# A change to a kernel

A Trainium2 kernel in Tile. Each change is traced through the code before it is run; then its result is given, and at the end why.

## The inputs

From the reference program:

~~~python
D_MODEL = 1024
BATCH = 1
SEQ = 2048
DEPTH = 1
D_MIX = D_MODEL
HEAD_DIM = 64
ATTN_WIDTH = D_MIX // 2
ATTN_HEADS = ATTN_WIDTH // HEAD_DIM
CONV_DIM = D_MIX - ATTN_WIDTH
CONV_GROUPS = 8
CONV_K = 3
D_FF = 2816
BLOCK_Q = 128
EPS = 1e-6
N_MOD = 6
IN_SPLITS = (ATTN_WIDTH, 2 * ATTN_WIDTH, 3 * ATTN_WIDTH, 3 * ATTN_WIDTH + ATTN_HEADS,
             3 * ATTN_WIDTH + ATTN_HEADS + CONV_DIM, 3 * ATTN_WIDTH + ATTN_HEADS + 2 * CONV_DIM)
D_IN = 3 * ATTN_WIDTH + ATTN_HEADS + 3 * CONV_DIM
kernel_name = "hymba_fox_shortconv_convffn_adaln"
_drawn_inputs = setup_inputs
def setup_inputs(seed: int = 0) -> dict:
    key = jax.random.key(seed)
    ks = jax.random.split(key, 16)
    f32 = jnp.float32
    nrm = lambda k, shape, std: jax.random.normal(k, shape, f32) * std
    return {
        "x": nrm(ks[0], (BATCH, SEQ, D_MODEL), 1.0),
        "c": nrm(ks[1], (BATCH, D_MODEL), 1.0),
        "w_ada": nrm(ks[2], (DEPTH, D_MODEL, N_MOD * D_MODEL), 0.5 * D_MODEL ** -0.5),
        "b_ada": nrm(ks[3], (DEPTH, N_MOD * D_MODEL), 0.02),
        "norm1_g": 1.0 + nrm(ks[4], (DEPTH, D_MODEL), 0.02),
        "w_in": nrm(ks[5], (DEPTH, D_MODEL, D_IN), D_MODEL ** -0.5),
        "b_forget": jax.random.uniform(ks[6], (DEPTH, ATTN_HEADS), f32, 1.0, 4.0),
        "q_norm_g": 1.0 + nrm(ks[7], (DEPTH, HEAD_DIM), 0.02),
        "k_norm_g": 1.0 + nrm(ks[8], (DEPTH, HEAD_DIM), 0.02),
        "conv_mix_w": nrm(ks[9], (DEPTH, CONV_K, CONV_DIM), CONV_K ** -0.5),
        "w_out": nrm(ks[10], (DEPTH, D_MIX, D_MODEL), D_MIX ** -0.5),
        "norm2_g": 1.0 + nrm(ks[11], (DEPTH, D_MODEL), 0.02),
        "w_up": nrm(ks[12], (DEPTH, D_MODEL, 2 * D_FF), D_MODEL ** -0.5),
        "ffn_conv_w": nrm(ks[13], (DEPTH, CONV_K, 2 * D_FF), CONV_K ** -0.5),
        "w_down": nrm(ks[14], (DEPTH, D_FF, D_MODEL), D_FF ** -0.5),
    }
def setup_inputs(seed=0):
    import zlib
    import numpy as np
    out = dict(_drawn_inputs(seed))
    spreads = {}
    factors = {'norm1_g': 6.038,
     'q_norm_g': 200.0,
     'k_norm_g': 200.0,
     'norm2_g': 63.172,
     'b_forget': 57.136}
    for name, (base, spread) in spreads.items():
        noise = np.random.default_rng([zlib.crc32(name.encode()), seed]).standard_normal(out[name].shape)
        drawn = base * np.exp(spread * noise) if base else spread * noise
        out[name] = __import__('jax').numpy.asarray(drawn.astype(out[name].dtype))
    for name, factor in factors.items():
        out[name] = (out[name] * factor).astype(out[name].dtype)
    return out
~~~

## The kernel

This version passes the check below. Parts that the changes do not touch are left out, as marked.

~~~python
from contextlib import ExitStack
from itertools import chain
import concourse.bass as bass
import concourse.tile as tile
from concourse import mybir
from concourse.masks import make_identity
from concourse._compat import with_exitstack
F32 = mybir.dt.float32
F32R = mybir.dt.float32r
F16 = mybir.dt.float16
BF16 = mybir.dt.bfloat16
I32 = mybir.dt.int32
AF = mybir.ActivationFunctionType
ALU = mybir.AluOpType
AX = mybir.AxisListType
PSUM = bass.MemoryType.PSUM
DRAM = bass.MemoryType.DRAM
P = 128
S = 2048
D = 1024
H = 8
DH = 64
AW = 512
CD = 512
DFF = 2816
# ... lines 26 to 31 stand in the diff
WU = (NT + 1) * P
WB = 9
LEAD = 1
GROUP = 2
MID = 7
HS = 1.0
LINES = 528
NTEMP = 7
@with_exitstack
def kernel_body(
    ctx: ExitStack,
    tc: tile.TileContext,
    x: bass.AP,
    c: bass.AP,
    w_ada: bass.AP,
    b_ada: bass.AP,
    norm1_g: bass.AP,
    w_in: bass.AP,
# ... lines 50 to 57 left out
    w_down: bass.AP,
    out: bass.AP,
):
    nc = tc.nc
    V, A, G, T = nc.vector, nc.scalar, nc.gpsimd, nc.tensor
    x, c, out = x[0], c[0:1], out[0]
    w_ada, b_ada, w_in, w_out, w_up, w_down = w_ada[0], b_ada[0:1], w_in[0], w_out[0], w_up[0], w_down[0]
    b_forget, ffn_conv_w, conv_mix_w = b_forget[0:1], ffn_conv_w[0], conv_mix_w[0]
    const = ctx.enter_context(tc.tile_pool(name="const", bufs=1))
    edge = ctx.enter_context(tc.tile_pool(name="edge", bufs=1, side="right"))
    edge.tile([P, 120], F32, name="edge")
    dram = ctx.enter_context(tc.tile_pool(name="dram", bufs=1, space=DRAM))
    q_hi = dram.tile([P, 4, S], F16, name="q_hi")
    q_lo = dram.tile([P, 4, S], F16, name="q_lo")
    k_hi = dram.tile([P, 4, S], F16, name="k_hi")
    k_lo = dram.tile([P, 4, S], F16, name="k_lo")
    v_sc = dram.tile([S, AW], F32, name="v_sc")
    v16_sc = dram.tile([4, S, 2, P], F16, name="v16_sc")
    nf_sc = dram.tile([H, S], F32, name="nf_sc")
# ... lines 77 to 83 stand in the diff
    V.tensor_copy(ident_b, ident)
    ones = const.tile([P, P], F32, name="ones")
    V.memset(ones, 1.0)
    maskb = const.tile([P, P], BF16, name="maskb")
    V.memset(maskb, 0.0)
    G.affine_select(out=maskb, in_=maskb, pattern=[[-1, P]], compare_op=ALU.is_ge, fill=NEG, base=0, channel_multiplier=1)
    cst = const.tile([P, P], F32, name="cst")
    g2n = const.tile([P, KD], F32, name="g2n")
    fcw = const.tile([P, 132], F32, name="fcw")
    a1 = const.tile([P, KD], F32, name="a1")
    sh1 = const.tile([P, KD], F32, name="sh1")
    a2 = const.tile([P, KD], F32, name="a2")
    sh2 = const.tile([P, KD], F32, name="sh2")
    cact = const.tile([P, KD], F32, name="cact")
    gq = const.tile([P, 2], F32, name="gq")
    qk = cst[:, 96:102]
    rg = cst[:, 104:112]
    gates = const.tile([P, 2 * D], F32, name="gates")
    halo = const.tile([P, 2 * NPAIR, 2], F32, name="halo")
    G.memset(halo, 0.0)
# ... lines 104 to 108 left out
    def rsqrt_steps(pool, v, n, tag):
# ... lines 110 to 112 left out
        yield V.tensor_scalar(b, v.bitcast(I32), 1, None, op0=ALU.logical_shift_right)
        yield V.tensor_scalar(y.bitcast(I32), b, -1.0, 1597463007.0, op0=ALU.mult, op1=ALU.add)
        yield V.tensor_scalar(v, v, -0.5, None, op0=ALU.mult)
        for it in range(3):
            yield V.tensor_tensor(t, y, y, op=ALU.mult)
            yield V.tensor_tensor(t, t, v, op=ALU.mult)
            yield V.scalar_tensor_tensor(v if it == 2 else y, t, 1.5, y, op0=ALU.add, op1=ALU.mult)
    def rsqrt(*args):
        for _ in rsqrt_steps(*args):
            pass
    def pool_copy(dst, src):
        G.tensor_scalar(dst, src, 1.0, 0.0, op0=ALU.mult, op1=ALU.add)
    K = tc.keep_in_program_order
    def mm3(acc, ah, al, bh, bl, first, last, pin=True):
        for a, b, st, sp in ((ah, bh, first, False), (ah, bl, False, False), (al, bh, False, last)):
            ins = T.matmul(acc, lhsT=a, rhs=b, start=st, stop=sp)
            if pin:
                K(ins)
    st = ExitStack()
    end = ctx.enter_context(ExitStack())
    with ExitStack() as ph:
        hap = tc.tile_pool(name="ha", bufs=1, side="right")
        ha = hap.__enter__()
        wpool = ph.enter_context(tc.tile_pool(name="wpool", bufs=8))
        ps_t = ph.enter_context(tc.tile_pool(name="ps_t", bufs=2, space=PSUM))
        ps_m = ph.enter_context(tc.tile_pool(name="ps_m", bufs=6, space=PSUM))
        h_hi = [[None] * 4 for _ in range(KD)]
        h_lo = [[None] * 4 for _ in range(KD)]
        def alloc_h(pool, chunks):
            for k in range(KD):
                for i in chunks:
                    h_hi[k][i] = pool.tile([P, 512], F32R, name=f"hh{k}_{i}")
                    h_lo[k][i] = pool.tile([P, 512], F32R, name=f"hl{k}_{i}")
        alloc_h(ha, (0, 1))
        def w_slice(src, shape):
            raw = wpool.tile(shape, F32, tag="wr", name="wr", bufs=4)
            nc.sync.dma_start(raw, src)
            return w_split(raw, shape)
        def w_split(raw, shape, eng=V):
            hi, lo = [
                wpool.tile([P, LINES], F32R, tag=t, name=t)[:, 0 : AW + H] if shape[1] == AW + H else wpool.tile(shape, F32R, tag=t, name=t)
                for t in ("wh", "wl")
            ]
            A.activation(hi, raw, AF.Copy)
            eng.tensor_tensor(lo, raw, hi.bitcast(F32), op=ALU.subtract)
            return hi, lo
        with ExitStack() as pa:
            ap = pa.enter_context(tc.tile_pool(name="ap", bufs=1, side="right"))
# ... lines 161 to 167 left out
            rows = lambda v: v.rearrange("a (r k) -> (a r) k", k=P)
            nc.sync.dma_start(sm[64:72, :], rows(c))
            nc.sync.dma_start(sm[0:48, :], rows(b_ada))
            nc.sync.dma_start(sm[48:56, :], rows(norm1_g))
            x_t = []
            def load_x(ch):
                for i in range(4 * ch, 4 * ch + 4):
                    x_t.append((wap_pool if ch == 1 else ap).tile([P, D], F32, tag="x", name="x_t", bufs=4))
# ... lines 176 to 178 left out
            T.transpose(pt[:, 0:P], sm, ident)
# ... lines 180 to 182 left out
            A.activation(ce, cc, AF.Exp, scale=-1.0)
            V.tensor_scalar(ce, ce, 1.0, None, op0=ALU.add)
# ... lines 185 to 187 left out
            V.scalar_tensor_tensor(bg, cst[:, KD : 2 * KD], 1.0, cst[:, 48:56], op0=ALU.add, op1=ALU.mult)
            wv = []
            def modulation(j, other=()):
                other = iter(other)
                pmod = ps_t.tile([P, 512], F32, tag="tr", name="pmod")
                wa = wap_pool.tile([P, KD, 2 * P], F32, tag="wa", name="wa")
                for s in range(2):
                    nc.sync.dma_start(
                        wa[:, :, s * P : (s + 1) * P],
                        w_ada[:, s * D + j * P : s * D + (j + 1) * P].rearrange("(k p) n -> p k n", p=P),
                    )
                raw = wap_pool.tile([P, LINES], F32, tag="wvr", name="wvr", bufs=4)[:, 0 : AW + H]
                nc.sync.dma_start(raw, w_in[j * P : (j + 1) * P, 2 * AW : 3 * AW + H])
                acc = [wap_pool.tile([P, 2 * P], F32, tag=f"mo{e}", name="acc", bufs=2) for e in range(2)]
                for k in range(KD):
                    a = acc[k % 2]
                    if k < 2:
                        K(V.tensor_scalar(a, wa[:, k, :], cact[:, k : k + 1], None, op0=ALU.mult))
                    else:
                        K(V.scalar_tensor_tensor(a, wa[:, k, :], cact[:, k : k + 1], a, op0=ALU.mult, op1=ALU.add))
                    for _ in range(2):
                        for ins in other:
                            K(ins)
                            break
                for ins in other:
                    K(ins)
                for s in range(2):
                    for e in range(2):
                        K(T.matmul(
                            pmod[:, s : s + 1], lhsT=acc[e][:, s * P : (s + 1) * P], rhs=ones[:, 0:1], start=e == 0, stop=e == 1
                        ))
                K(A.activation(sh1[:, j : j + 1], pmod[:, 0:1], AF.Identity, bias=cst[:, j : j + 1]))
                K(A.activation(
# ... lines 221 to 223 left out
                wv.append(w_split(raw, [P, AW + H]))
            def normalize(ch):
                ss = ap.tile([P, 16], F32, tag="ss", name="ss", bufs=2)[:, 0:4]
                for t in range(4):
                    i = ch * 4 + t
                    junk = ap.tile([P, D], BF16, tag="junk", name="junk")
                    K(A.activation(junk, x_t[i], AF.Square, accum_out=ss[:, t : t + 1]))
                yield V.tensor_scalar(ss, ss, 1.0 / D, EPS, op0=ALU.mult, op1=ALU.add)
                yield from rsqrt_steps(ap, ss, 4, "r")
                for t in range(4):
                    i = ch * 4 + t
                    if ch < 1 and t % 2:
                        G.tensor_scalar(x_t[i], x_t[i], ss[:, t : t + 1], 0.0, op0=ALU.mult, op1=ALU.add)
                    else:
                        K(V.tensor_scalar(x_t[i], x_t[i], ss[:, t : t + 1], None, op0=ALU.mult))
            def transpose_in(ch, k):
                pt = ps_t.tile([P, 512], F32, tag="tr", name="pt")
                for t in range(4):
                    K(T.transpose(pt[:, t * P : (t + 1) * P], x_t[ch * 4 + t][:, k * P : (k + 1) * P], ident))
                hf32 = ap.tile([P, 512], F32, tag="hf", name="hf32", bufs=2)
                K(A.activation(hf32, pt, AF.Identity, bias=sh1[:, k : k + 1], scale=a1[:, k : k + 1]))
                if ch:
                    pool_copy(h_hi[k][ch], hf32)
                else:
                    K(A.activation(h_hi[k][ch], hf32, AF.Copy))
                rest = lambda: K(V.tensor_tensor(h_lo[k][ch], hf32, h_hi[k][ch].bitcast(F32), op=ALU.subtract))
# ... lines 250 to 252 left out
            def value_products(pv, ch, t, k):
                ah, al = h_hi[k][ch][:, t * P : (t + 1) * P], h_lo[k][ch][:, t * P : (t + 1) * P]
                for n in range(2):
                    bh, bl = wv[k][0][:, n * 260 : (n + 1) * 260], wv[k][1][:, n * 260 : (n + 1) * 260]
                    mm3(pv[n][:, 0:260], ah, al, bh, bl, k == 0, k == KD - 1)
# ... lines 258 to 260 left out
            early = [[ps_m.tile([P, 512], F32, tag="mm", name="pv") for _ in range(2)] for _ in range(3)]
            for k in range(KD + 2):
# ... lines 263 to 268 left out
                if k == KD - 1:
# ... lines 270 to 272 left out
                    next(norms)
# ... lines 274 to 278 left out
            nc.sync.dma_start(sm3[56:64, :], rows(norm2_g))
            nc.sync.dma_start(sm3[72:84, :], rows(conv_mix_w))
            for i, g in enumerate((q_norm_g, k_norm_g)):
                for j in range(2):
                    nc.sync.dma_start(sm3[84 + i : 85 + i, j * DH : (j + 1) * DH], g)
            fr = rows(ffn_conv_w)
            nc.sync.dma_start(sm2, fr[0:P, :])
            nc.sync.dma_start(sm3[86:90, :], fr[P:132, :])
            for ch in range(4):
# ... lines 288 to 290 left out
                if ch == 2:
                    load_x(3)
                    for g, col in ((0, 2 * D), (1, 5 * D)):
                        nc.sync.dma_start(gates[:, g * D : (g + 1) * D], b_ada[0, col : col + D].partition_broadcast(P))
                for t in range(4):
# ... lines 296 to 300 left out
                    else:
                        pv = [ps_m.tile([P, 512], F32, tag="mm", name="pv") for _ in range(2)]
                        for k in range(KD):
                            value_products(pv, ch, t, k)
                            first = {3: 1, 6: 2, 11: 3}
                            if i in first and k >= 4:
                                transpose_in(first[i], k - 4)
                            elif i - 1 in first and k < 4:
                                transpose_in(first[i - 1], k + 4)
                            elif (i, k) == (4, 4):
# ... lines 311 to 315 left out
                    K(A.activation(vt[:, 0:260], pv[0][:, 0:260], AF.Copy))
# ... lines 317 to 329 left out
        bp = ph.enter_context(tc.tile_pool(name="bp", bufs=2))
# ... lines 331 to 336 left out
        V.tensor_tensor(e_, e_, f2, op=ALU.max)
        A.activation(e_, e_, AF.Exp, scale=-1.0)
        V.tensor_scalar(s_, e_, 2.0, None, op0=ALU.add)
        V.reciprocal(s_, s_)
        V.tensor_tensor(s_, s_, e_, op=ALU.mult)
        V.tensor_tensor(e_, s_, s_, op=ALU.mult)
# ... lines 343 to 345 left out
        V.scalar_tensor_tensor(p_, p_, 1.0, s_, op0=ALU.add, op1=ALU.mult)
        V.tensor_scalar(e_, f2, 0.0, None, op0=ALU.min)
        V.scalar_tensor_tensor(f2, p_, -2.0, e_, op0=ALU.mult, op1=ALU.add)
        tri = bp.tile(n, F32, tag="p_", name="tri", bufs=1)
        G.affine_select(out=tri, in_=ones, pattern=[[1, P]], compare_op=ALU.is_ge, fill=0.0, base=0, channel_multiplier=-1)
# ... lines 351 to 431 left out
        def project(w, col, gain, dst_hi, dst_lo, hooks, lull, following):
# ... lines 433 to 447 left out
            for i in range(NT):
                ch, t = divmod(i, 4)
                acc = ps_m.tile([P, 512], F32, tag="mm", name="acc")
# ... lines 451 to 488 left out
        def modulate(m):
            col, q = ((3, 0), (4, 1), (2, 2), (5, 3))[m // 4][0] * D, m % 4
            acc = bp.tile([P, 256], F32, tag="mo", name="mo", bufs=2)
# ... lines 492 to 512 left out
            def rows():
# ... lines 514 to 569 left out
        def load_head(h):
            pr, r0 = h // 2, (h % 2) * DH
            r1 = r0 + DH
            tiles, steps = [], []
# ... lines 574 to 584 left out
        for j in range(4):
# ... lines 586 to 589 left out
            for ch in range(4):
                if j == 3 and ch == 2:
                    hap.__exit__(None, None, None)
                    sp = st.enter_context(tc.tile_pool(name="sp", bufs=2, side="right"))
                    head, steps = load_head(0)
# ... lines 595 to 597 left out
                for name in ("x", "c", "b"):
                    pr[name] = ps_m.tile([P, 512], F32, tag="mm", name="pr")
                    for k in range(KD):
                        wh, wl = w[name][k // 4]
# ... lines 602 to 630 left out
    fb = end.enter_context(tc.tile_pool(name="fb", bufs=1))
    rim = fb.tile([P, 32], F32, name="rim")
    sums, om, osc, oinv = rim[:, 0:16], rim[:, 16:18], rim[:, 18:20], rim[:, 20:21]
    def raw_tile():
        return fq.tile([P, 1024], F32, tag="raw", name="raw", bufs=4)
    def pair_tiles():
        return (
            fq.tile([P, 1024], F32R, tag="hi", name="hi", bufs=4),
            fq.tile([P, 1024], F32R, tag="lo", name="lo", bufs=4),
# ... lines 640 to 643 left out
    wo, kept, src, wp, mp = {}, {}, {}, {}, {}
    def load_out(n):
        hf, k = n // 8, order[n % 8]
        n0 = hf * 512
        wo[k, hf] = t = fb.tile([P, 512], F32, tag=f"wo{k}{hf}", name="wo")
        K(nc.sync.dma_start(t, w_out[k * P : (k + 1) * P, n0 : n0 + 512]))
        if n == 0:
            wo["junk"] = fb.tile([P, 1024], BF16, tag="src7", name="junk")
# ... lines 652 to 661 left out
        pt = pool.tile([P, 512], F32, tag="x", name="pt")
# ... lines 663 to 666 left out
        pt = pool.tile([P, 512], F32, tag="x", name="pt")
# ... lines 668 to 670 left out
        K(V.tensor_scalar(bits, bits, 0x7F800000, None, op0=ALU.bitwise_and))
        K(V.reciprocal(osc, osc))
        K(V.tensor_scalar(bits, bits, 0x7F800000, None, op0=ALU.bitwise_and))
        K(V.tensor_scalar(osc, osc, 16384.0, None, op0=ALU.mult))
# ... lines 675 to 677 left out
    def load_mixed(Q, i):
        k, cols = order[i], slice(Q * 512, (Q + 1) * 512)
        src[Q, k] = fb.tile([P, 512], F32, tag=f"src{i}", name="src")
        K(nc.sync.dma_start(src[Q, k], m_at[k][:, cols] if k < 4 else m_cv[k - 4][:, cols]))
    def scaled_pair(tile, raw, scale):
        hi, lo = tile[:, 0:512], tile[:, 512:1024]
        K(A.activation(hi, raw, AF.Copy, scale=scale))
        K(V.scalar_tensor_tensor(lo, raw, scale, hi, op0=ALU.mult, op1=ALU.subtract))
        return hi, lo
    def prepare(Q, hf, i):
        k = order[i]
        if Q == 0:
            if i % 2 == 0:
                wp["two"] = fq.tile([P, 2048], F16, tag=("hi", "lo")[hf], name="wp", bufs=4)
            n0 = i % 2 * 1024
            wp[k, hf] = scaled_pair(wp["two"][:, n0 : n0 + 1024], wo[k, hf], osc[:, 1:2])
        if hf == 0:
            mp[Q, k] = scaled_pair(fb.tile([P, 1024], F16, tag=f"wo{k}{Q % 2}", name="mp"), src[Q, k], osc[:, 0:1])
            if Q < 3:
                load_mixed(Q + 1, i)
    def mixed():
        todo = [(Q, hf, i) for Q in range(4) for hf in range(2) for i in range(8)]
        prepare(*todo[0])
        ready = 1
        yield
        for n, (Q, hf, i) in enumerate(todo):
            n0, k = hf * 512, order[i]
            rows = [slice((Q * 4 + t) * P, (Q * 4 + t + 1) * P) for t in range(4)]
            while ready < min(n + (3 if n < 14 else 5), 64):
                prepare(*todo[ready])
                ready += 1
            if hf == 0 and i == 2:
                if Q < 3:
                    kept[Q] = [wide_temp()[:, 0:D] if Q == 1 else raw_tile() for _ in range(4)]
                    for xp, r in zip(kept[Q], rows):
                        K(nc.sync.dma_start(xp, x[r, :]))
            if Q == 3 and i == 2:
                kept[3] = [fb.tile([P, 512], F32, tag=f"src{4 * hf + t}", name="x_q") for t in range(4)]
                for xp, r in zip(kept[3], rows):
                    K(nc.sync.dma_start(xp, x[r, n0 : n0 + 512]))
            if i == 0:
                acc = [ps_d.tile([P, 512], F32, tag="d", name="acc") for _ in range(4)]
            if i != 6:
                for t in range(4):
                    for e in (i,) if i < 7 else (6, 7):
                        a, b = [m[:, t * P : (t + 1) * P] for m in mp[Q, order[e]]]
                        mm3(acc[t], a, b, *wp[order[e], hf], e == 0, e == 7)
            if i == 7:
                for t in range(4):
                    xp = kept[Q][t][:, n0 : n0 + 512] if Q < 3 else kept[Q][t]
                    K(V.scalar_tensor_tensor(xp, acc[t], oinv, xp, op0=ALU.mult, op1=ALU.add))
                    if Q == 3:
                        G.dma_start(x1_sc[Q * 4 + t][:, n0 : n0 + 512], xp)
                    elif hf:
                        G.dma_start(x1_sc[Q * 4 + t], kept[Q][t])
            yield
    with ExitStack() as ph:
        cs = ph.enter_context(tc.tile_pool(name="cs", bufs=6))
        cp = ph.enter_context(tc.tile_pool(name="cp", bufs=2))
        ps_s = st.enter_context(tc.tile_pool(name="ps_s", bufs=4, space=PSUM, side="right"))
# ... lines 738 to 748 left out
        for h in range(H):
            for u in range(NT // 2):
                rows = [], []
                for p, i in enumerate((NT - 1 - u, u)):
                    w = (i + 1) * P
                    for c0 in range(0, w, 512):
                        rows[p].append((h, u, p, i, c0, min(w - c0, 512), c0 + 512 >= w))
                for n in range(4):
                    chunks += [r[n] for r in rows if n < len(r)]
        products = []
        def product(g):
            if len(products) > g:
                return
            while len(products) < min(g + GROUP, len(chunks)):
                h, u, _, i, c0, cw, last = chunks[len(products)]
# ... lines 764 to 766 left out
                K(T.matmul(ps[:, 0:cw], lhsT=qt, rhs=kh[:, c0 : c0 + cw], start=True, stop=False))
                K(T.matmul(ps[:, 0:cw], lhsT=qt, rhs=kl[:, c0 : c0 + cw], start=False, stop=not last))
                if last:
                    K(T.matmul(ps[:, cw - P : cw], lhsT=ident_b, rhs=maskb, start=False, stop=True))
                products.append(ps)
        taken[0] = 0
        def scores(un):
# ... lines 774 to 779 left out
            while taken[0] < len(chunks) and chunks[taken[0]][:2] == (un["h"], un["u"]):
                _, _, p, i, c0, cw, last = chunks[taken[0]]
# ... lines 782 to 787 left out
                K(V.tensor_tensor_reduce(
                    out=s_t[:, o0 + c0 : o0 + c0 + cw], in0=ps[:, 0:cw], in1=nf[:, c0 : c0 + cw], scale=1.0,
                    scalar=-3.0e38 if g == 0 else mx[:, p, g - 1 : g],
                    op0=ALU.add, op1=ALU.max, accum_out=mx[:, p, g : g + 1],
                ))
                if last:
# ... lines 794 to 796 left out
        def weights(un):
            s_t = un["s"]
            nb = cs.tile([P, 2], F32, tag="nb", name="nb")
            K(A.activation(nb, un["mx"], AF.Copy, scale=qk[:, 5:6], bias=LN_PS))
            for p, (_, n, b0) in enumerate(un["parts"]):
                cols = s_t[:, b0 * P : (b0 + n) * P]
                K(A.activation(cols, cols, AF.Exp, bias=nb[:, p : p + 1], scale=qk[:, 4:5], accum_out=un["l"][:, p : p + 1]))
                yield
            un["wide"] = wide = cp.tile([P, 2, WU - WB * P], F16, tag="wide", name="wide", bufs=3)
        def turn(un):
# ... lines 807 to 811 left out
            K(G.tensor_scalar(wide[:, 0, :], s_t[:, WB * P : WU], 1.0, 0.0, op0=ALU.mult, op1=ALU.add))
            K(G.tensor_tensor(wide[:, 1, :], s_t[:, WB * P : WU], wide[:, 0, :], op=ALU.subtract))
            nc.sync.dma_start_transpose(far.rearrange("p a b n -> p (a b) n"), wide.rearrange("p a n -> p (a n)"))
            late = []
            def blocks(b0):
                nb = min(4, WB - b0)
                pt = ps_x.tile([P, 512], F32, tag="x", name="pt")
                for b in range(nb):
                    K(T.transpose(pt[:, b * P : (b + 1) * P], s_t[:, (b0 + b) * P : (b0 + b + 1) * P], ident))
                th, tl = [near[:, a, b0 : b0 + nb, :].rearrange("p b n -> p (b n)") for a in range(2)]
                K(A.activation(th, pt[:, 0 : nb * P], AF.Copy))
                late.append((tl, pt[:, 0 : nb * P], th))
            def rest():
                tl, pt, th = late.pop(0)
                K(V.tensor_tensor(tl, pt, th, op=ALU.subtract))
# ... lines 827 to 839 left out
        def values(un):
            near, far = un["t"]
            h = un["h"]
            rings.append(rings.pop(0))
            po2 = rings[0]
            for p, (i, n, b0) in enumerate(un["parts"]):
                po = po2[:, p, :]
                for b in range(n):
# ... lines 848 to 851 left out
                    K(T.matmul(po, lhsT=t[:, 0, :], rhs=vh, start=b == 0, stop=False))
                    K(T.matmul(po, lhsT=t[:, 0, :], rhs=vl, start=False, stop=False))
                    K(T.matmul(po, lhsT=t[:, 1, :], rhs=vh, start=False, stop=b == n - 1))
# ... lines 855 to 860 left out
        def store(at, pr, chs):
            for ch in chs:
                pt = ps_x.tile([P, 512], F32, tag="x", name="pt")
                for t in range(4):
                    K(T.transpose(pt[:, t * P : (t + 1) * P], at[:, ch * 4 + t, :], ident))
                if pr < 3:
                    tm = fb.tile([P, 512], F32, tag=f"src{ch}", name="tm")
                else:
                    tm = cp.tile([P, 1024], F32, tag="wide", name="tm", bufs=3)[:, 0:512]
                K(A.activation(tm, pt, AF.Copy, scale=vi))
# ... lines 871 to 876 left out
        for s in range(H * nu + 8):
            h, u = divmod(s, nu)
            run = []
            if h < H:
                if u == 0:
                    steps = []
                    if h + 1 < H:
                        heads[h + 1], steps = load_head(h + 1)
                    if h % 2 == 0:
                        if h:
                            v16.append(load_values(h // 2))
                        at = cp.tile([P, NT, P], F32, tag="at", name="at")
                elif h + 1 < H:
                    steps[u - 1]()
                units.append({"h": h, "u": u, "at": at})
            for back, stage in ((1, weights), (0, scores), (2, turn), (4, values)):
                if 0 <= s - back < H * nu:
                    run.append(stage(units[s - back]))
            if s >= 16 and s % 16 in (0, 4):
                slow.append(store(units[s - 5]["at"], (s - 16) // 16, (0, 3) if s % 16 == 0 else (1, 2)))
            if s % 2 == 0 and 28 <= s < 60:
                gated.append(load_out((s - 28) // 2))
            if (H - 1) * nu <= s < H * nu - 1:
                load_mixed(0, s - (H - 1) * nu)
            if s == 61:
                slow.append(out_scales(ps_x))
            if s == H * nu:
                st.close()
                fq = end.enter_context(tc.tile_pool(name="fq", bufs=2, side="right"))
                ps_d = end.enter_context(tc.tile_pool(name="ps_d", bufs=4, space=PSUM, side="right"))
            if s == H * nu:
                mix = mixed()
                next(mix)
            n = 0
            while run or n < 3:
                run = [g for g in run if next(g, 1) is None]
                n += 1
                if n == 3:
                    slow = [g for g in slow if next(g, 1) is None]
            if 28 <= s < 60 and s % 2:
                gated[-1][0]()
            if 30 <= s <= 60 and s % 2 == 0:
                gated[(s - 30) // 2][1]()
            if s == H * nu:
                load_mixed(0, 7)
            if s >= H * nu:
                next(mix)
        for g in slow:
            for _ in g:
                pass
    with ExitStack() as ph:
        fp = ph.enter_context(tc.tile_pool(name="fp", bufs=1))
        ps_u = ph.enter_context(tc.tile_pool(name="ps_u", bufs=3, space=PSUM))
        ps_n = ph.enter_context(tc.tile_pool(name="ps_n", bufs=1, space=PSUM))
        def temp():
# ... lines 932 to 942 stand in the diff
        def low(raw, hi, lo):
            K(V.tensor_tensor(lo, raw, hi, op=ALU.subtract))
        def pair(name, k):
            both = fp.tile([P, 1024], F16, tag=f"{name}{k}", name=name)
            bt[name, k] = both[:, 0:512], both[:, 512:1024]
# ... lines 948 to 955 stand in the diff
            K(A.activation(h, pt, AF.Identity, bias=sh2[:, k : k + 1], scale=a2[:, k : k + 1]))
            return h
        def norm2(Q):
            if Q == 0:
                fp.tile([P, 96], F32, name="rim2")
            ss = fp.tile([P, 16], F32, tag="ss", name="ss", bufs=2)[:, 0:4]
            xn[Q] = kept[Q] if Q < 2 else [wide_temp()[:, 0:D] for _ in range(4)]
            if Q >= 2:
                for t in range(4):
                    K(nc.sync.dma_start(xn[Q][t], x1_sc[Q * 4 + t]))
                yield
            for t in range(4):
                junk = fp.tile([P, D], BF16, tag="t2", name="junk", bufs=NTEMP)
                K(A.activation(junk, xn[Q][t], AF.Square, accum_out=ss[:, t : t + 1]))
                if t % 2:
                    yield
            K(V.tensor_scalar(ss, ss, 1.0 / D, EPS, op0=ALU.mult, op1=ALU.add))
            for ins in rsqrt_steps(fp, ss, 4, "r"):
                K(ins)
# ... lines 975 to 981 stand in the diff
                        h = columns(Q, 4 * n + k)
# ... lines 983 to 994 stand in the diff
                high(b2, b22[0])
                diff(t3, b2, b1)
                diff(b1, b1, b11[0])
                low(b2, *b22)
                yield
                diff(b1, b1, b11[1])
                high(b1, t1s[0])
                high(t3, t3s[0])
                diff(b2, b2, b1)
                low(b1, *t1s)
                low(t3, *t3s)
                high(b2, t2s[0])
                yield
                diff(t4, b21[1], b2)
# ... lines 1009 to 1015 stand in the diff
        add = lambda o, a, b: K(V.tensor_tensor(o, a, b, op=ALU.add))
        sub = lambda o, a, b: K(V.tensor_tensor(o, a, b, op=ALU.subtract))
        used = [0]
        def up_pair():
            n, j = divmod(used[0], 4)
            used[0] += 1
            return [fb.tile([P, 1024], F16, tag=f"wo{order[2 * j + e]}{n % 2}", name="pair") for e in range(2)]
        def up_weights(i):
            raws = [raw_tile() if i else fp.tile([P, 1024], F32, tag="first", name="raw", bufs=2) for _ in range(2)]
            for raw, ct in zip(raws, (i, NPAIR + i)):
                nc.sync.dma_start(
                    raw.rearrange("p (k n) -> p k n", n=P), w_up[:, ct * P : (ct + 1) * P].rearrange("(k p) n -> p k n", p=P)
                )
            (a11, a12), (a21, a22) = [[raw[:, 0:512], raw[:, 512:1024]] for raw in raws]
            pa, pb, pc, pd = [up_pair() for _ in range(4)]
            for raw in raws[::-1]:
                K(A.activation(raw, raw, AF.Copy, scale=rg[:, 1:2]))
            ops = [*halves(pa), *halves(pb), *halves(pc), halves(pd)[0]]
            s1 = temp()
            yield ops
            add(s1, a21, a22)
            sub(a21, a11, a21)
            yield
            high(raws[0], pa[0])
            yield
            low(raws[0], *pa)
            sub(a11, s1, a11)
            sub(a12, a12, a11)
            high(s1, ops[6][0])
            low(s1, *ops[6])
            yield
            high(raws[0], pb[0])
            yield
            low(raws[0], *pb)
            yield
            high(raws[1], pc[0])
            yield
            low(raws[1], *pc)
            yield
        ready = {}
        def first_weights():
            wts = up_weights(0)
            ready["ops"] = next(wts)
            ready["wts"] = wts
# ... lines 1060 to 1070 stand in the diff
            K(A.activation(hi, raw, AF.Copy))
            K(V.tensor_tensor(lo, raw, hi.bitcast(F32), op=ALU.subtract))
            y, wd = halves((hi, lo))
# ... lines 1074 to 1087 stand in the diff
                for k in range(4):
                    c = slice(k * P, (k + 1) * P)
                    bh, bl = bt[name, k]
                    for a, b, st, sp in (
                        (ah[:, c], bh, first and k == 0, False), (ah[:, c], bl, False, False), (al[:, c], bh, False, k == 3)
                    ):
                        K(T.matmul(acc, lhsT=a, rhs=b, start=st, stop=sp, skip_group_check=True))
            def keep_halo(u, ct):
                if hv == 0:
                    K(A.activation(halo[:, ct, :], u[:, 1024:1026], AF.Copy))
            def tap(u, ct):
                y = wide_temp()[:, 0:1024]
                K(A.activation(y, u[:, 0:1024], AF.Copy, scale=fcw[:, ct : ct + 1]))
                return y
            def taps(y, u, ct):
                for m in (1, 2):
                    K(V.scalar_tensor_tensor(y, u[:, m : m + 1024], fcw[:, m * 44 + ct : m * 44 + ct + 1], y, op0=ALU.mult, op1=ALU.add))
            def finish(i, p1, Y, gate, val, yg):
                taps(yg, gate, i)
                add(val[:, 2:514], p1, Y)
                yield
                yv = tap(val, NPAIR + i)
                keep_halo(val, NPAIR + i)
# ... lines 1111 to 1123 stand in the diff
                ]
                next(wts)
                if last:
                    next(last)
                next(wts)
                product(X, o11, "b11", True)
                wts = up_weights(i + 1) if i + 1 < NPAIR else first_pairs(hv)
                ops = next(wts)
                p1 = temp()
# ... lines 1133 to 1138 stand in the diff
                product(Y, os2, "t2", True)
                u2 = temp()
                add(u2, p1, Y)
                next(wts)
                if last:
                    next(last)
                product(X, o12, "b21", False)
                K(A.activation(gate[:, 2:514], X, AF.Copy))
                next(wts)
                next(wts)
                product(Z, os1, "t1", True)
                p5 = temp()
                K(A.activation(p5, Z, AF.Copy))
                product(Y, os3, "t3", False)
                u3 = temp()
                add(u3, p1, Y)
                add(val[:, 514:1026], u3, p5)
                product(Z, os4, "b22", False)
                next(wts)
                add(gate[:, 514:1026], u2, Z)
                yg = tap(gate, i)
                keep_halo(gate, i)
                next(wts)
# ... lines 1162 to 1173 stand in the diff
                        loaded += 1
                    pairs[todo[split]] = split_pair(raws.pop(todo[split]))
                    split += 1
# ... lines 1177 to 1200 stand in the diff
        early = chain(steps[0], (None for _ in range(1)), steps[1], weights)
        for n, _ in enumerate(mix, 8):
            if n >= 17 and n % 8 != 7:
                next(early, None)
        for _ in early:
# ... lines 1206 to 1212 stand in the diff
def kernel(**inputs):
    import numpy as _np
    import concourse.bacc as _bacc
    import concourse.tile as _tile
    from concourse import mybir as _mybir
    from concourse.bass_utils import run_bass_kernel_spmd as _run
    nc = _bacc.Bacc("TRN2", target_bir_lowering=False, num_devices=1)
    arrays, args = {}, []
    for name in _INS:
        a = _np.ascontiguousarray(inputs[name])
        arrays[f"in_{name}_dram"] = a
        args.append(nc.dram_tensor(f"in_{name}_dram", a.shape, _mybir.dt.from_np(a.dtype), kind="ExternalInput").ap())
    for i, (shape, dtype) in enumerate(_OUTS):
        dt = _mybir.dt.from_np(_np.dtype(dtype))
        args.append(nc.dram_tensor(f"out_{i}_dram", shape, dt, kind="ExternalOutput").ap())
    with _tile.TileContext(nc) as tc:
        kernel_body(tc, *args)
    r = _run(nc, [arrays], core_ids=[0])
    return r.results[0]["out_0_dram"]
~~~

## The check

Each version is built for the chip and then run in the instruction-level simulator with its race detector on. The run must end, and the outputs must be finite and agree with the reference within bounds. A version can fail by a data race, a semaphore race, a deadlock, NaN or inf, wrong values, a read of memory that it has not written, or a refusal by the build. The simulator fills memory that was never written with NaN and refuses most reads of bytes that still belong to an earlier tile. Tile gives a tile its slot at its first write; tiles of one tag take their slots in the order in which the code first writes them, while other ready work may be reordered; a deadlock over slots is found when the kernel is built. The race detector takes semaphore waits and drains, with what follows from them, as order. Queue order serves between TensorE's matmuls and transposes, except in the row-tile case below; on another engine it does not order a compute instruction's write after an earlier compute instruction's read, whatever the distance. It also counts as data races, when nothing orders them, two engines on one PSUM bank and 32-partition quadrant, reads included; two matmuls from different row tiles of one tiling mode into one bank and quadrant; and two Pool instructions in which different Q7 cores both read or both write the same 16 partitions, the cores being counted from each operand's start partition. A wait on an engine's compute instruction covers its earlier compute instructions. Most reads of SBUF or PSUM bytes last written under another tensor's name are refused, padding included.

## Change 1, to the kernel above

~~~diff
--- before.py
+++ after.py
@@ -26,6 +26,7 @@
 NT = S // P
 KD = D // P
 NPAIR = DFF // P
+NJ = NPAIR // 2
 EPS = 1e-6
 NEG = -1.0e38
 LN_PS = 9.704060527839234
@@ -77,7 +78,8 @@
     m_at = [dram.tile([P, S], F32, name=f"m_at{i}") for i in range(4)]
     m_cv = [dram.tile([P, S], F32, name=f"m_cv{i}") for i in range(4)]
     x1_sc = [dram.tile([P, D], F32, name=f"x1_sc{i}") for i in range(NT)]
-    y_sc = [dram.tile([P, S], F32, name=f"y_sc{i}") for i in range(NPAIR)]
+    y_op = {n: [dram.tile([P, D], F32, name=f"y_{n}_{j}") for j in range(NJ)] for n in ("b11", "b21", "b22", "t1", "t2", "t3", "t4")}
+    w_op = {n: [dram.tile([P, D], F32, name=f"w_{n}_{j}") for j in range(NJ)] for n in ("a11s3", "a12a22", "s1s2", "s4")}
     ident = const.tile([P, P], F32, name="ident")
     make_identity(nc, ident)
     ident_b = const.tile([P, P], BF16, name="ident_b")
@@ -932,11 +934,6 @@
             return fp.tile([P, 512], F32, tag="t2", name="t2", bufs=NTEMP)
         def wide_temp():
             return fp.tile([P, 1040], F32, tag="w4", name="w4", bufs=5)[:, 0:1026]
-        def add_gated(acc, gate, src, dst):
-            g = temp()
-            K(V.tensor_tensor(g, acc, gate, op=ALU.mult))
-            K(V.tensor_tensor(src, src, g, op=ALU.add))
-            nc.sync.dma_start(dst, src)
         bt = {}
         def high(raw, hi):
             K(A.activation(hi, raw, AF.Copy))
@@ -948,8 +945,9 @@
             return bt[name, k]
         diff = lambda o, a, b: K(V.tensor_tensor(o, a, b, op=ALU.subtract))
         xn = {}
+        spare = {"bank": lambda: ps_n.tile([P, 512], F32, tag="n", name="pt")}
         def columns(Q, k):
-            pt = ps_n.tile([P, 512], F32, tag="n", name="pt")
+            pt = spare["bank"]()
             for t in range(4):
                 K(T.transpose(pt[:, t * P : (t + 1) * P], xn[Q][t][:, k * P : (k + 1) * P], ident))
             h = temp()
@@ -975,7 +973,7 @@
             for t in range(4):
                 K(V.tensor_scalar(xn[Q][t], xn[Q][t], ss[:, t : t + 1], None, op0=ALU.mult))
                 if t % 2:
-                    yield
+                    yield "bank" if t == 3 else None
             for k in range(4):
                 if Q % 2 == 0:
                     for n, name in enumerate(("b11", "b21")):
@@ -983,12 +981,12 @@
                         hi, lo = pair(name, k)
                         high(h, hi)
                         low(h, hi, lo)
-                        yield
+                        yield None if (k, n) == (3, 1) else "bank"
                     continue
                 b1 = columns(Q, k)
                 if k:
                     low(t4, *t4s)
-                yield
+                yield "bank"
                 b2, t3, t4 = columns(Q, 4 + k), temp(), temp()
                 b22, t1s, t2s, t3s, t4s = [pair(name, k) for name in ("b22", "t1", "t2", "t3", "t4")]
                 b11, b21 = bt["b11", k], bt["b21", k]
@@ -1009,7 +1007,7 @@
                 low(b2, *t2s)
                 K(V.tensor_tensor(t4, t4, b21[0], op=ALU.add))
                 high(t4, t4s[0])
-                yield
+                yield "bank" if k < 3 else None
             if Q % 2:
                 low(t4, *t4s)
                 yield
@@ -1060,11 +1058,17 @@
             for _ in range(5):
                 next(wts)
                 yield
-        def load_pair(n, i):
-            Q, hf = divmod(n, 2)
+        plan = (("a11", "b11"), ("s2", "t2"), ("a12", "b21"), ("s3", "t3"), ("s1", "t1"), ("a22", "t4"), ("s4", "b22"))
+        place = {
+            "a11": ("a11s3", 0), "s3": ("a11s3", 1), "a12": ("a12a22", 0), "a22": ("a12a22", 1), "s1": ("s1s2", 0), "s2": ("s1s2", 1),
+            "s4": ("s4", 0),
+        }
+        def load_pair(hv, p, j):
+            w, y = plan[p]
+            n, e = place[w]
             raw = raw_tile()
-            K(nc.sync.dma_start(raw[:, 0:512], y_sc[i][:, Q * 512 : (Q + 1) * 512]))
-            K(nc.sync.dma_start(raw[:, 512:1024], w_down[i * P : (i + 1) * P, hf * 512 : (hf + 1) * 512]))
+            K(nc.sync.dma_start(raw[:, 0:512], y_op[y][j][:, hv * 512 : (hv + 1) * 512]))
+            K(nc.sync.dma_start(raw[:, 512:1024], w_op[n][j][:, e * 512 : (e + 1) * 512]))
             return raw
         def split_pair(raw):
             hi, lo = pair_tiles()
@@ -1074,14 +1078,64 @@
             return (*y, *wd)
         raws, pairs = {}, {}
         def first_pairs(hv):
-            for i in range(3):
-                raws[4 * hv, i] = load_pair(4 * hv, i)
-            yield
-            for i in range(3):
-                pairs[4 * hv, i] = split_pair(raws.pop((4 * hv, i)))
+            for j in range(3):
+                raws[hv, 0, j] = load_pair(hv, 0, j)
+            yield
+            for j in range(3):
+                pairs[hv, 0, j] = split_pair(raws.pop((hv, 0, j)))
                 yield
             while True:
                 yield
+        stores = []
+        def store_later(dst, src):
+            stores.append(lambda: K(nc.sync.dma_start(dst, src)))
+        def flush():
+            while stores:
+                stores.pop(0)()
+        def gadd(o, a, b):
+            K(G.tensor_tensor(o, a, b, op=ALU.add))
+        def gsub(o, a, b):
+            K(G.tensor_tensor(o, a, b, op=ALU.subtract))
+        sums = {}
+        def down_inputs(i, hv, y):
+            j = i // 2
+            cols = slice(hv * 512, (hv + 1) * 512)
+            a, b = y[:, 0:512], y[:, 512:1024]
+            if i % 2 == 0:
+                t12 = fq.tile([P, 1024], F32, tag="lo", name="t12", bufs=4)
+                K(nc.sync.dma_start(y_op["b11"][j][:, cols], a))
+                gsub(t12[:, 0:512], b, a)
+                store_later(y_op["t1"][j][:, cols], t12[:, 0:512])
+                sums["t12"], sums["b"] = t12, b
+                return
+            t12, b12 = sums["t12"], sums["b"]
+            t34 = fq.tile([P, 1024], F32, tag="lo", name="t34", bufs=4)
+            K(nc.sync.dma_start(y_op["b21"][j][:, cols], a))
+            K(nc.sync.dma_start(y_op["b22"][j][:, cols], b))
+            gsub(t12[:, 512:1024], b, t12[:, 0:512])
+            gsub(t34[:, 0:512], b, b12)
+            gsub(t34[:, 512:1024], a, t12[:, 512:1024])
+            store_later(y_op["t2"][j][:, cols], t12[:, 512:1024])
+            store_later(y_op["t3"][j][:, cols], t34[:, 0:512])
+            store_later(y_op["t4"][j][:, cols], t34[:, 512:1024])
+        def down_weights(j):
+            wa, wb = [fp.tile([P, 1024], F32, tag="first", name="wd", bufs=2) for _ in range(2)]
+            for e, w in enumerate((wa, wb)):
+                K(nc.sync.dma_start(w, w_down[(2 * j + e) * P : (2 * j + e + 1) * P, :]))
+            yield
+            wc, wd = [fq.tile([P, 1024], F32, tag="lo", name="wd", bufs=4) for _ in range(2)]
+            a11, a21, a12, a22 = wa[:, 0:512], wa[:, 512:1024], wb[:, 0:512], wb[:, 512:1024]
+            s1, s2, s4 = wc[:, 0:512], wc[:, 512:1024], wd[:, 0:512]
+            for w in (wa, wb):
+                K(G.tensor_tensor(w, w, gates[:, D : 2 * D], op=ALU.mult))
+            gadd(s1, a21, a22)
+            gsub(a21, a11, a21)
+            gsub(s2, s1, a11)
+            gsub(s4, a12, s2)
+            for n, w in (("a11s3", wa), ("a12a22", wb), ("s1s2", wc)):
+                store_later(w_op[n][j], w)
+            store_later(w_op["s4"][j][:, 0:512], s4)
+            yield
         def up(hv):
             def product(acc, pair, name, first):
                 ah, al = pair
@@ -1111,13 +1165,17 @@
                 K(A.activation(yg, yg, AF.Silu))
                 taps(yv, val, NPAIR + i)
                 yield
-                K(V.tensor_tensor(yv, yg, yv, op=ALU.mult))
-                nc.sync.dma_start(y_sc[i][:, hv * 1024 : (hv + 1) * 1024], yv)
+                y = fq.tile([P, 1024], F32, tag="hi", name="y", bufs=4)
+                K(V.tensor_tensor(y, yg, yv, op=ALU.mult))
+                down_inputs(i, hv, y)
                 yield
             wts, ops = ready.pop("wts"), ready.pop("ops")
             last = None
             for i in range(NPAIR):
                 o11, o12, os2, os4, os3, o22, os1 = ops
+                flush()
+                if hv == 0 and i % 2:
+                    next(wsum)
                 X, Y, Z = [
                     (ps_u.tile([P, 512], F32, tag="u", name="acc") if i % 2 else ps_d.tile([P, 512], F32, tag="d", name="acc"))
                     for _ in range(3)
@@ -1133,6 +1191,9 @@
                 K(A.activation(p1, X, AF.Copy))
                 if last:
                     next(last)
+                if hv == 0 and i % 2 == 0:
+                    wsum = down_weights(i // 2)
+                    next(wsum)
                 gate, val = wide_temp(), wide_temp()
                 for u, ct in ((gate, i), (val, NPAIR + i)):
                     K(A.activation(u[:, 0:2], halo[:, ct, :], AF.Copy))
@@ -1162,12 +1223,44 @@
                 product(Y, o22, "t4", False)
                 last = finish(i, p1, Y, gate, val, yg)
             return last
-        def down(hv, side):
-            todo = [(n, i) for n in range(4 * hv, 4 * hv + 4) for i in range(NPAIR)]
+        def down(hv, side, other):
+            todo = [(hv, p, j) for p in range(7) for j in range(NJ)]
             loaded = split = 3
-            for e, (n, i) in enumerate(todo):
-                Q, n0 = n // 2, n % 2 * 512
-                rows = [slice((Q * 4 + t) * P, (Q * 4 + t + 1) * P) for t in range(4)]
+            rows = [[slice((Q * 4 + t) * P, (Q * 4 + t + 1) * P) for t in range(4)] for Q in (2 * hv, 2 * hv + 1)]
+            u2, u3 = [[fb.tile([P, 512], F32, tag=f"src{4 * n + t}", name="u") for t in range(4)] for n in range(2)]
+            bank = {
+                "d": lambda: ps_d.tile([P, 512], F32, tag="d", name="pt"),
+                "n": lambda: ps_n.tile([P, 512], F32, tag="n", name="pt"),
+            }
+            xs = {}
+            def x1_tiles(c, n):
+                xs[c, n] = [fb.tile([P, 512], F32, tag=f"wo{4 * c + t}1", name="xs") for t in range(4)]
+                for xp, r in zip(xs[c, n], rows[c]):
+                    K(nc.sync.dma_start(xp, x1_sc[r.start // P][:, n * 512 : (n + 1) * 512]))
+            def write(c, n, t, src):
+                K(nc.sync.dma_start(out[rows[c][t], n * 512 : (n + 1) * 512], src))
+            def evict(p, t):
+                a = acc[t]
+                if p == 0:
+                    K(A.activation(u2[t], a, AF.Copy))
+                elif p == 1:
+                    add(u2[t], u2[t], a)
+                elif p == 2:
+                    add(xs[0, 0][t], xs[0, 0][t], a)
+                    write(0, 0, t, xs[0, 0][t])
+                elif p == 3:
+                    add(u3[t], u2[t], a)
+                    gadd(u3[t], u3[t], xs[1, 1][t])
+                elif p == 4:
+                    add(u3[t], u3[t], a)
+                    write(1, 1, t, u3[t])
+                else:
+                    c, n = ((0, 1), (1, 0))[p - 5]
+                    add(xs[c, n][t], xs[c, n][t], a)
+                    write(c, n, t, xs[c, n][t])
+            extra = {(2, 2): (0, 0), (2, 6): (1, 1), (4, 3): (0, 1), (5, 2): (1, 0)}
+            sets, need = {}, None
+            for e, (_, p, j) in enumerate(todo):
                 while split < min(e + 3, len(todo)):
                     if loaded == split:
                         raws[todo[loaded]] = load_pair(*todo[loaded])
@@ -1177,24 +1270,41 @@
                 while loaded < min(e + 6, len(todo)):
                     raws[todo[loaded]] = load_pair(*todo[loaded])
                     loaded += 1
-                if i == 0:
-                    acc = [ps_d.tile([P, 512], F32, tag="d", name="acc") for _ in range(4)]
-                if i == NPAIR - 3:
-                    xs = [fb.tile([P, 512], F32, tag=f"src{n % 2 * 4 + t}", name="xs") for t in range(4)]
-                    for xp, r in zip(xs, rows):
-                        K(nc.sync.dma_start(xp, x1_sc[r.start // P][:, n0 : n0 + 512]))
-                if i != NPAIR - 2:
+                if (p, j) == (0, 4):
+                    flush()
+                if (p, j) in extra:
+                    x1_tiles(*extra[p, j])
+                if j == 6 and p in (4, 5):
+                    c, n = ((0, 1), (1, 0))[p - 4]
+                    for t in range(4):
+                        gadd(xs[c, n][t], xs[c, n][t], u2[t])
+                if j == 0:
+                    if p in (0, 4):
+                        sets["a"] = [ps_d.tile([P, 512], F32, tag="d", name="acc") for _ in range(4)]
+                    elif p in (1, 3):
+                        sets["b"] = [ps_u.tile([P, 512], F32, tag="u", name="acc") for _ in range(3)] + [bank["n"]()]
+                    acc = sets["b" if p in (1, 3, 5) else "a"]
+                if j != NJ - 2:
                     for t in range(4):
                         c = slice(t * P, (t + 1) * P)
-                        for j in (i,) if i < NPAIR - 1 else (i - 1, i):
-                            yh, yl, wh, wl = pairs[n, j]
-                            mm3(acc[t], yh[:, c], yl[:, c], wh, wl, j == 0, j == NPAIR - 1)
-                if e < 3 or e % 2 == 0:
-                    next(side, None)
-                if i == NPAIR - 1:
-                    for t in range(4):
-                        add_gated(acc[t], gates[:, D + n0 : D + n0 + 512], xs[t], out[rows[t], n0 : n0 + 512])
-            for _ in side:
+                        for jj in (j,) if j < NJ - 1 else (j - 1, j):
+                            yh, yl, wh, wl = pairs[hv, p, jj]
+                            for a, b, st, sp in (
+                                (yh, wh, jj == 0 and p in (0, 1, 3, 4), False), (yh, wl, False, False), (yl, wh, False, jj == NJ - 1)
+                            ):
+                                K(T.matmul(acc[t], lhsT=a[:, c], rhs=b, start=st, stop=sp, skip_group_check=True))
+                        if j == NJ - 1:
+                            evict(p, t)
+                window = p in (0, 2, 3, 6) and (p == 0 or j >= 2)
+                spare["bank"] = bank["d" if p == 3 else "n"]
+                for _ in range(2 if p == 2 and j >= 4 else 1):
+                    if need != "bank" or window:
+                        need = next(side, "end")
+                        if need == "end":
+                            next(other, None)
+                    else:
+                        next(other, None)
+            for _ in chain(side, other):
                 pass
         steps = {Q: norm2(Q) for Q in range(4)}
         weights = first_weights()
@@ -1206,7 +1316,7 @@
             pass
         for hv in range(2):
             last = up(hv)
-            down(hv, last if hv else chain(last, steps[2], steps[3], first_weights()))
+            down(hv, *((last, iter(())) if hv else (chain(last, steps[2], steps[3]), first_weights())))
 _INS = ["x", "c", "w_ada", "b_ada", "norm1_g", "w_in", "b_forget", "q_norm_g", "k_norm_g", "conv_mix_w", "w_out",
         "norm2_g", "w_up", "ffn_conv_w", "w_down"]
 _OUTS = [((1, 2048, 1024), "float32")]
~~~

### Trace

1. The diff, hunk by hunk.
 - `NJ` is 11. The DRAM scratch `y_sc` is replaced by `y_op` (7 names × 11) and `w_op` (4 × 11), all [128,1024] F32.
 - `add_gated` is removed. `columns` takes its PSUM bank through `spare["bank"]`. `norm2` yields "bank" before some steps.
 - `load_pair` and `first_pairs` are re-keyed by (hv, p, j).
 - New helpers: `store_later`/`flush`, `gadd`/`gsub` on Pool, `down_inputs` (tags `lo`) and `down_weights` (tags `first`, `lo`).
 - `finish` puts `y` in tag `hi`. `up` calls `flush`, `next(wsum)` and `down_weights`.
 - `down` runs seven products over `ps_d`, `ps_u` and `ps_n`, with `src*` and `wo*1` tiles.
 - The final call passes two side generators.

2. Algebra. With even rows of `w_down` as `wa` and odd rows as `wb`, a11, a21, a12 and a22 are the blocks by output half and contraction half. `gsub(t12[:, 0:512], b, a)` gives t1=b12-b11. Then t2=b22-t1, t3=b22-b12 and t4=b21-t2. The weights give s1=a21+a22, s3=a11-a21, s2=s1-a11 and s4=a12-s2. With p1=a11·b11, p6=s2·t2, p7=s3·t3 and p5=s1·t1, the evictions give c11=p1+a12·b21, c22=p1+p6+p7+p5, c21=p1+p6+p7+a22·t4 and c12=p1+p6+p5+s4·b22. `extra` loads (0,0), (1,1), (0,1) and (1,0) match the writes. The gate multiplies whole columns of the weights before the sums, which is linear. Values agree.

3. PSUM accumulation. p=2 reuses set a with start false after p=0 stopped. The bits survive, because the Trainium skill's PSUM page says that, transposes of 1- or 2-byte elements apart (this kernel has none on TensorE), only a `first_mm` matmul over the same bank and quadrants clears them, and no other tile gets those banks while the set lives. Closed.

4. Does a transpose take a bank that set b holds? Set b holds `n` in p=1 and from p=3 to p=5. `window` admits p=0, 2, 3 and 6, with `d` chosen for p=3, when set a has been evicted by p=2. Each `columns` call is preceded by a yield of "bank": after t==3, between the b11/b21 calls, and before each of the two calls for odd Q. No call slips through.

5. Are DRAM bytes written before they are read? b11 j=10 is stored in trip 21 of `up`. `a11s3` j=10 is queued in trip 21 and flushed at `(p, j) == (0, 4)`. Its load is index 10, issued at e=5 since `loaded < e+6`. The `t2` stores are flushed at e=4 too, because `finish(21)` takes three steps, at e=0, 1 and 2. `s4` is written and read only in 0:512. This closes by program order, with Tile making the dependency.

6. Tag `first`, 2 slots. `down_weights(0)` comes after the second `next(wts)` of trip 0, which ends use of the raws from `first_weights`. For each j, the stores are flushed at the start of trip 2j+2, before the next pair loads mid-trip. For j=10 the flush is at (0,4), and `other` cannot run during p=0. Closed.

7. Tags `wo*1`. `up_pair` call 21 has parity 1 and is finished with when `xs` is written at (2,2). The `first_weights` call for hv=1 is number 22, parity 0. Disjoint. `u2`/`u3` take `src0` to `src7`, free by then.

8. Tag `lo`, 4 slots, steady state. In odd trip 2j+1, `flush()` issues the stores of the earlier t12 and t34. Then `next(wsum)` writes wc and wd, and the third `next(last)` writes a new t12. In trip 2j+2 the flush issues the stores of wc and wd, and t34 follows. At most four are held, with every release earlier in the code. A middle trip is fine.

9. Tag `lo`, last trip with hv=0, i=21. `flush()` comes first, so the stores queued next by `next(wsum)` for wc and wd (j=10) stay queued. The only later flush is in `down` at (0,4). After `wts = ... first_pairs(hv)`, `next(wts)` loads three raws. Then in code order:
 - after `add(u2, p1, Y)`, `next(wts)` writes pair 0's `lo`;
 - `next(last)` runs the third step of `finish(20)`, writing t12;
 - after the `gate` copy, two `next(wts)` write the `lo` of pairs 1 and 2.
 Held slots before pair 1: wc, wd, pair 0, t12, which is four of four. Demand is six.

10. Can any of the four be released before pair 1's `lo` is written?
 - t12 needs `finish(21)` and the flush at (0,4), whose reads and stores come later.
 - wc and wd need sync DMAs at (0,4). These are kept in order behind the loads of e=0, indices 3, 4 and 5. `raw` has 4 slots. Raws 1 and 2 cannot be released, as pair 1's `K(V.tensor_tensor(lo, raw, ...))` has not run and pair 2 is behind it. Loads 3 and 4 take the other two slots and load 5 stalls, so the flush is never reached.
 - pair 0 needs the matmuls of p=0, j=0. On TensorE these are kept after `product(Y, o22, "t4", False)`, which overwrites Y after `add(u3, p1, Y)` reads it. That add is a kept Vector instruction after pair 1's stalled `lo`.

11. Does reordering help? Pair 1's subtraction and `add(u3, ...)` both go through `K`, as do the products, the p=0 matmuls and the loads, so their queue order is fixed. If t12 took its slot later, wc, wd and pairs 0, 1 and 2 would still need five, and pair 2 also precedes `add(u3, ...)`. The cycle stands: pair 1's `lo` waits for pair 0's matmuls, which wait for `add(u3)`, which waits for pair 1's `lo`.

12. Would hv=1 also stall? There wc and wd are absent; t12 and pairs 0 to 2 make four, and the later ones wait only on matmuls ahead of them. The fault belongs to hv=0.

13. Weighing. Algebra, banks, DRAM order and the other tags close. The `lo` slots at the end of the first `up` form a cycle on every schedule that honours `K`, and slot deadlocks are found when the kernel is built, before any run. The forecast is a deadlock.

Verdict before the run: it deadlocks (chance of passing: 5 in 100).

### Result

The version deadlocked.

~~~text
DeadlockException: Deadlock detected!
Tile raw_18723 (needed by I-18725, InstDMACopy from kernel.py::1024) is waiting for a slot of tag 'first' of pool 'fp' (bufs=2); all of that tag's slots are held by wd_18118, wd_18119.
Tile lo_18317 (needed by I-18319, InstTensorTensor from kernel.py::1076) is waiting for a slot of tag 'lo' (without tag= or offset=, a tile's tag is its name) of pool 'fq' (bufs=4); all of that tag's slots are held by lo_18295, t12_18300, wd_18231, wd_18232.
Tile raw_18395 (needed by I-18396, InstDMACopy from kernel.py::1070) is waiting for a slot of tag 'raw' (without tag= or offset=, a tile's tag is its name) of pool 'fq' (bufs=4); all of that tag's slots are held by raw_18262, raw_18265, raw_18389, raw_18392.
If the tiles on a line above must be live at the same time, raise bufs= for their tag or give some of them another tag.
  line 1338, in kernel: with _tile.TileContext(nc) as tc:
~~~

## Trying a fix

Steps 9 and 10 found it: `lo_18317` is pair 1's `lo`; its four holders are pair 0 (`lo_18295`), `t12_18300` and the j=10 `wc` and `wd` (`wd_18231`, `wd_18232`). `raw_18395` and `raw_18723` wait behind that cycle. The cure tried here issues the j=10 weight stores before `first_pairs` loads.

~~~diff
--- before.py
+++ after.py
@@ -1177,4 +1177,6 @@
                 if hv == 0 and i % 2:
                     next(wsum)
+                    if i == NPAIR - 1:
+                        flush()
                 X, Y, Z = [
                     (ps_u.tile([P, 512], F32, tag="u", name="acc") if i % 2 else ps_d.tile([P, 512], F32, tag="d", name="acc"))
~~~

In trip 21 the stores of `wa`, `wb`, `wc` and `wd` now precede the pair loads on the sync queue, so both tags free. `lo` then holds `t12` and pairs 0 to 2, exactly four. In `down`, `t34` follows pair 2's matmuls, and pairs 5 and 6 wait only for those of pairs 3 and 4. Earlier trips are unchanged. The remaining risk is a fault in `down` that the build never reached. Chance of passing: 85 in 100.

The patched version passed the check.

The build now finishes and the simulated run passes, so the check found no second fault behind the first; the patched version was not run on a chip. The patch cures the fault. `raw_18395` does not merely wait behind the cycle: it is the load of index 5, kept ahead of the flush at (0,4) on the sync queue, and so it is one of the waits that kept `wc` and `wd` in their slots, as step 10 has it. It gives up the deferral for the last weight set alone: those stores, which wait for the Pool sums, now stand ahead of the loads of `first_pairs`. Calling `next(wsum)` before `flush()` in odd trips is another place, untested here.

## Why change 1 failed

The deciding rule is in the check: tiles of one tag are first written in code order, and a deadlock over slots is found when the kernel is built. A slot is released only after its tile's last use, and a store still in a Python list is such a use, standing wherever `flush()` later issues it. Before the change, tag `lo` served only the pairs at this point, and `finish` issued its store at once, so no slot waited for a later flush.

On a chip. The build stops while the instructions are being ordered, so no program exists and nothing reaches a chip.

The trace in hindsight. Steps 9 to 11 decided it; their cycle holds, and the demand of six against four recounts correctly. Two phrases in them are wrong. The flush at (0,4) in step 9 is the next one, not the only later one: `up(1)` and `down(1)` flush too, but behind it. In step 10 `product(Y, o22, "t4", False)` does not overwrite Y but adds to it, as its last argument is false; it must still wait for the read by `add(u3, p1, Y)`.

Step 7 names the wrong function in "`up_pair` call 21 has parity 1": the count meant is of `up_weights` calls, from 0. That call, number 21, makes `up_pair` calls 84 to 87, and 84 // 4 = 21, which is odd. The 22 of the same step is likewise an `up_weights` number; its conclusion stands. The even and odd rows of step 2 are blocks of 128 rows, as `w_down[(2 * j + e) * P : (2 * j + e + 1) * P, :]` shows; its algebra stands.

Step 6 closed the `first` slots by the flush at (0,4), which the failing version never reached; the message lists that tag as a further victim. Step 12 is wrong in "only on matmuls ahead of them" if that means code order: pair 5's `lo` waits for pair 3's matmuls, which the code writes after it. Those matmuls are on another engine and do not need pair 5, so there is no cycle. The patched version passed, which settles the doubts of steps 2 to 5 and 12 for the simulator.

To carry over. When stores are deferred into a list that a later `flush()` issues, follow the last trip to the next flush: count the slots the unstored tiles hold, and check that nothing which the flush waits for, directly or through other waits, can proceed only with one of those slots.
